# Moving the softmax row normalisation from Pool to the Vector engine, and redistributing the copies of transposed probabilities between Scalar and Vector

A Trainium2 kernel in raw Bass, reviewed for correctness before it was run.

## The reference

~~~python
import jax, jax.numpy as jnp
from jax import lax
import numpy as np
D_MODEL = 1024
BATCH = 1
SEQ = 1024
DEPTH = 1
DEC_BATCH = 8
DEC_SEQ = 4
PAST_LEN = 8192
PAGE_SIZE = 128
HEAD_DIM = 64
N_HEADS = 8
D_ATTN = N_HEADS * HEAD_DIM
D_CONV = D_MODEL - D_ATTN
CONV_WIDTH = 3
WINDOWS = (128, 512, 2048)
DILATIONS = (1, 4, 16)
MAX_WINDOW = max(WINDOWS)
Q_BLOCK = 128
D_IN = 3 * D_ATTN + 3 * D_CONV
D_FF = -(-8 * D_MODEL // (3 * 256)) * 256
RMS_EPS = 1e-6
ATTN_SCALE = HEAD_DIM ** -0.5
NEG_INF = -1e30
kernel_name = "hymba_longnet_shortconv_step"
def rms_norm(x, g):
    xf = x.astype(jnp.float32)
    y = xf * lax.rsqrt(jnp.mean(xf * xf, axis=-1, keepdims=True) + RMS_EPS)
    return (y * g.astype(jnp.float32)).astype(x.dtype)
def alibi_slopes():
    return jnp.exp2(-8.0 * jnp.arange(1, N_HEADS + 1, dtype=jnp.float32) / N_HEADS)
def _project(xn, w_in):
    b, t, _ = xn.shape
    z = xn @ w_in
    q, k, v, hc, gb, gc = jnp.split(
        z, [D_ATTN, 2 * D_ATTN, 3 * D_ATTN, 3 * D_ATTN + D_CONV, 3 * D_ATTN + 2 * D_CONV], axis=-1)
    heads = lambda a: a.reshape(b, t, N_HEADS, HEAD_DIM)
    return heads(q), heads(k), heads(v), hc, gb, gc
def _short_conv(u_ext, w_conv, t):
    acc = w_conv[0] * u_ext[:, 0:t]
    for i in range(1, CONV_WIDTH):
        acc = acc + w_conv[i] * u_ext[:, i:i + t]
    return acc
def _dilated_prompt(q, k, v, window, dilation, slopes):
    b, s, h, hd = q.shape
    nk = window // dilation
    n_sub = s // dilation
    nb = -(-n_sub // Q_BLOCK)
    lp = nb * Q_BLOCK
    def classes(a, front):
        a = a.reshape(b, n_sub, dilation, h, hd).transpose(0, 2, 1, 3, 4)
        return jnp.pad(a, ((0, 0), (0, 0), (front, lp - n_sub), (0, 0), (0, 0)))
    qb = classes(q, 0).reshape(b, dilation, nb, Q_BLOCK, h, hd)
    kidx = jnp.arange(nb)[:, None] * Q_BLOCK + jnp.arange(Q_BLOCK + nk)[None, :]
    kb = jnp.take(classes(k, nk), kidx, axis=2)
    vb = jnp.take(classes(v, nk), kidx, axis=2)
    s_qk = jnp.einsum('brnqhd,brnkhd->brnhqk', qb, kb) * ATTN_SCALE
    dist = jnp.arange(Q_BLOCK)[:, None] + nk - jnp.arange(Q_BLOCK + nk)[None, :]
    key_sub = kidx - nk
    valid = (dist >= 0)[None] & (dist <= nk)[None] & (key_sub >= 0)[:, None, :]
    bias = -slopes[:, None, None] * (dilation * dist).astype(jnp.float32)[None]
    s_qk = jnp.where(valid[None, None, :, None], s_qk + bias, NEG_INF)
    m = s_qk.max(-1)
    p = jnp.exp(s_qk - m[..., None])
    l = p.sum(-1)
    o = jnp.einsum('brnhqk,brnkhd->brnqhd', p, vb) / jnp.swapaxes(l, -1, -2)[..., None]
    def back(a):
        a = a.reshape((b, dilation, lp) + a.shape[4:])[:, :, :n_sub]
        return jnp.swapaxes(a, 1, 2).reshape((b, s) + a.shape[3:])
    return back(jnp.swapaxes(m, -1, -2)), back(jnp.swapaxes(l, -1, -2)), back(o)
def _dilated_sample(q, k_all, v_all, n_past, window, dilation, slopes):
    t = q.shape[1]
    nk = window // dilation
    j = jnp.arange(nk + 1)
    idx = n_past + jnp.arange(t)[:, None] - dilation * j[None, :]
    valid = idx >= 0
    idx = jnp.maximum(idx, 0)
    kg = k_all[:, idx]
    vg = v_all[:, idx]
    s_qk = (jnp.einsum('bthd,btjhd->bhtj', q, kg) * ATTN_SCALE
            - slopes[:, None, None] * (dilation * j).astype(jnp.float32))
    s_qk = jnp.where(valid, s_qk, NEG_INF)
    m = s_qk.max(-1)
    p = jnp.exp(s_qk - m[..., None])
    l = p.sum(-1)
    o = jnp.einsum('bhtj,btjhd->bthd', p, vg) / jnp.swapaxes(l, 1, 2)[..., None]
    return jnp.swapaxes(m, 1, 2), jnp.swapaxes(l, 1, 2), o
def _merge_branches(parts):
    m = jnp.stack([p[0] for p in parts])
    l = jnp.stack([p[1] for p in parts])
    o = jnp.stack([p[2] for p in parts])
    w = l * jnp.exp(m - m.max(0, keepdims=True))
    return (w[..., None] * o).sum(0) / w.sum(0)[..., None]
def _finish(x, attn_o, conv_o, w_out, norm_ffn_g, w_gate, w_up, w_down):
    b, t, _ = x.shape
    mix = jnp.concatenate([attn_o.reshape(b, t, D_ATTN).astype(x.dtype), conv_o], axis=-1)
    h = x + mix @ w_out
    hn = rms_norm(h, norm_ffn_g)
    return h + (jax.nn.silu(hn @ w_gate) * (hn @ w_up)) @ w_down
def _layer_prompt(x, norm_mix_g, w_in, w_conv, w_out, norm_ffn_g, w_gate, w_up, w_down):
    t = x.shape[1]
    xn = rms_norm(x, norm_mix_g)
    q, k, v, hc, gb, gc = _project(xn, w_in)
    slopes = alibi_slopes()
    qf, kf, vf = q.astype(jnp.float32), k.astype(jnp.float32), v.astype(jnp.float32)
    parts = [_dilated_prompt(qf, kf, vf, w, d, slopes) for w, d in zip(WINDOWS, DILATIONS)]
    attn_o = _merge_branches(parts)
    u = gc * hc
    u_ext = jnp.pad(u, ((0, 0), (CONV_WIDTH - 1, 0), (0, 0)))
    conv_o = gb * _short_conv(u_ext, w_conv, t)
    y = _finish(x, attn_o, conv_o, w_out, norm_ffn_g, w_gate, w_up, w_down)
    keep = min(MAX_WINDOW, t)
    return y, k[:, t - keep:], v[:, t - keep:], u_ext[:, -(CONV_WIDTH - 1):]
def _layer_sample(x, k_buf, v_buf, conv_buf, norm_mix_g, w_in, w_conv, w_out,
                  norm_ffn_g, w_gate, w_up, w_down):
    t = x.shape[1]
    xn = rms_norm(x, norm_mix_g)
    q, k, v, hc, gb, gc = _project(xn, w_in)
    slopes = alibi_slopes()
    n_past = k_buf.shape[1]
    k_all = jnp.concatenate([k_buf.astype(k.dtype), k], axis=1).astype(jnp.float32)
    v_all = jnp.concatenate([v_buf.astype(v.dtype), v], axis=1).astype(jnp.float32)
    qf = q.astype(jnp.float32)
    parts = [_dilated_sample(qf, k_all, v_all, n_past, w, d, slopes)
             for w, d in zip(WINDOWS, DILATIONS)]
    attn_o = _merge_branches(parts)
    u = gc * hc
    u_ext = jnp.concatenate([conv_buf.astype(u.dtype), u], axis=1)
    conv_o = gb * _short_conv(u_ext, w_conv, t)
    y = _finish(x, attn_o, conv_o, w_out, norm_ffn_g, w_gate, w_up, w_down)
    return y, k, v, u_ext[:, -(CONV_WIDTH - 1):]
def setup_inputs(seed: int = 0) -> dict:
    key = jax.random.key(seed)
    ks = jax.random.split(key, 16)
    f32 = jnp.float32
    n_buf = min(MAX_WINDOW, PAST_LEN)
    def nrm(k, shape, scale):
        return jax.random.normal(k, shape, f32) * scale
    return {
        'x_prompt': nrm(ks[0], (BATCH, SEQ, D_MODEL), 1.0),
        'x_sample': nrm(ks[1], (DEC_BATCH, DEC_SEQ, D_MODEL), 1.0),
        'state_attn_k': nrm(ks[2], (DEPTH, DEC_BATCH, n_buf, N_HEADS, HEAD_DIM), 1.0),
        'state_attn_v': nrm(ks[3], (DEPTH, DEC_BATCH, n_buf, N_HEADS, HEAD_DIM), 1.0),
        'state_conv': nrm(ks[4], (DEPTH, DEC_BATCH, CONV_WIDTH - 1, D_CONV), 1.0),
        'norm_mix_g': 1.0 + nrm(ks[5], (DEPTH, D_MODEL), 0.01),
        'w_in': nrm(ks[6], (DEPTH, D_MODEL, D_IN), D_MODEL ** -0.5),
        'w_conv': nrm(ks[7], (DEPTH, CONV_WIDTH, D_CONV), CONV_WIDTH ** -0.5),
        'w_out': nrm(ks[8], (DEPTH, D_ATTN + D_CONV, D_MODEL), (D_ATTN + D_CONV) ** -0.5),
        'norm_ffn_g': 1.0 + nrm(ks[9], (DEPTH, D_MODEL), 0.01),
        'w_gate': nrm(ks[10], (DEPTH, D_MODEL, D_FF), D_MODEL ** -0.5),
        'w_up': nrm(ks[11], (DEPTH, D_MODEL, D_FF), D_MODEL ** -0.5),
        'w_down': nrm(ks[12], (DEPTH, D_FF, D_MODEL), D_FF ** -0.5),
        'norm_final_g': 1.0 + nrm(ks[13], (D_MODEL,), 0.01),
    }
def reference(x_prompt, x_sample, state_attn_k, state_attn_v, state_conv, norm_mix_g, w_in,
              w_conv, w_out, norm_ffn_g, w_gate, w_up, w_down, norm_final_g):
    yp, ys = x_prompt, x_sample
    kp_l, vp_l, cp_l, ks_l, vs_l, cs_l = [], [], [], [], [], []
    for layer in range(DEPTH):
        yp, kp, vp, cp = _layer_prompt(yp, norm_mix_g[layer], w_in[layer], w_conv[layer],
                                       w_out[layer], norm_ffn_g[layer], w_gate[layer],
                                       w_up[layer], w_down[layer])
        ys, ks, vs, cs = _layer_sample(ys, state_attn_k[layer], state_attn_v[layer],
                                       state_conv[layer], norm_mix_g[layer], w_in[layer],
                                       w_conv[layer], w_out[layer], norm_ffn_g[layer],
                                       w_gate[layer], w_up[layer], w_down[layer])
        kp_l.append(kp); vp_l.append(vp); cp_l.append(cp)
        ks_l.append(ks); vs_l.append(vs); cs_l.append(cs)
    y_prompt = rms_norm(yp, norm_final_g)
    y_sample = rms_norm(ys, norm_final_g)
    new_k_prompt = jnp.stack(kp_l)
    new_v_prompt = jnp.stack(vp_l)
    new_conv_prompt = jnp.stack(cp_l)
    new_k_sample = jnp.stack(ks_l)
    new_v_sample = jnp.stack(vs_l)
    new_conv_sample = jnp.stack(cs_l)
    return (y_prompt, y_sample, new_k_prompt, new_v_prompt, new_conv_prompt,
            new_k_sample, new_v_sample, new_conv_sample)
_drawn_inputs = setup_inputs
def setup_inputs(seed=0):
    import zlib
    import numpy as np
    out = dict(_drawn_inputs(seed))
    spreads = {}
    factors = {'norm_mix_g': 3.827,
     'norm_ffn_g': 39.864,
     'norm_final_g': 30.028,
     'state_attn_k': 2.942,
     'state_attn_v': 3.572}
    for name, (base, spread) in spreads.items():
        noise = np.random.default_rng([zlib.crc32(name.encode()), seed]).standard_normal(out[name].shape)
        drawn = base * np.exp(spread * noise) if base else spread * noise
        out[name] = __import__('jax').numpy.asarray(drawn.astype(out[name].dtype))
    for name, factor in factors.items():
        out[name] = (out[name] * factor).astype(out[name].dtype)
    return out
~~~

## The kernel before

This version passed the check below.

Parts that the change does not touch are left out, as marked.

~~~python
from contextlib import ExitStack
import numpy as np
import concourse.bass as bass
from concourse import mybir
F32 = mybir.dt.float32
F32R = mybir.dt.float32r
I32 = mybir.dt.int32
I16 = mybir.dt.int16
ALU = mybir.AluOpType
ACT = mybir.ActivationFunctionType
AX = mybir.AxisListType
P = 128
D = 1024
KT = D // P
PROMPT = 1024
NB, NT = 8, 4
SAMP = NB * NT
TOK = PROMPT + SAMP
NC = 3
CH = TOK // NC
HEADS, HD = 8, 64
DA = HEADS * HD
PAST = 2048
FF = 2816
GROUPS = FF // (2 * P)
EPS = 1e-6
LN2, LN3 = float(np.log(2.0)), float(np.log(3.0))
MASKED = -1e30
SLOPE = [2.0 ** -(h + 1) for h in range(HEADS)]
FAR = 1536
KEYS = 4 * FAR // 16 + PAST - FAR
KBLK = KEYS // P
ROW = KEYS + SAMP
HALF = ROW // 2
QK_UNITS, V_UNITS, CONV_UNITS, OUT_UNITS, FFN_UNITS = 8, 4, 12, 8, 6 * GROUPS
UNITS = QK_UNITS + V_UNITS + CONV_UNITS + OUT_UNITS + FFN_UNITS
CONV0 = QK_UNITS + V_UNITS
OUT0 = CONV0 + CONV_UNITS
FFN0 = OUT0 + OUT_UNITS
RING = 3
STAGE = 2
QK_JOBS = QK_UNITS * NC
VT = PROMPT // P + 1
V_JOBS = 2 * VT
CONV_JOBS = CONV_UNITS * NC
IN_JOBS = QK_JOBS + V_JOBS + CONV_JOBS
def f32(ap):
    return ap.bitcast(F32)
def build(nc, xT, w, gains, taps, conv_state, state_k, state_v, yT, kT, v_out, conv_tail):
    with ExitStack() as ctx:
        def sb(name, shape, dt=F32):
            return ctx.enter_context(nc.sbuf_tensor(name, shape, dt))
        def sem(name):
            return ctx.enter_context(nc.semaphore(name))
        with nc.sbuf_tensor("late", [P, 2, KT, TOK], F32) as late:
# ... lines 56 to 63 left out
        with nc.sbuf_tensor("v_buf", [P, 2, 2048], F32) as v_buf:
# ... lines 65 to 77 left out
        gate_cell = sb("gate_cell", [P, 2])
        row_neg, row_sum, row_rec = (sb(n, [P, 8]) for n in ("row_neg", "row_sum", "row_rec"))
        k_s = sb("k_s", [P, 4, SAMP])
        v_s = sb("v_s", [SAMP, DA])
# ... lines 82 to 118 left out
        p_turn = [[v_buf[:, b, :].rearrange("p (k t) -> p k t", k=KT) for b in range(2)],
                  [late_p[:, 2048 * b:2048 * b + 2048].rearrange("p (k t) -> p k t", k=KT) for b in range(2)]]
        def prow(t, h):
            i = t % KT
            n = P * (i + 1)
            if i == 0:
                return out32[:, :, :].rearrange("p a t -> p (a t)")[:, 1024 + P * h:1024 + P * h + P]
            if i == 1:
                return s_turn[:, 2 * h:2 * h + 2, :].rearrange("p a t -> p (a t)")
            base, room = ((3840, 768), (0, 896), (1792, 1024))[(i - 2) % 3]
            return resid[:, base + room * h:base + room * h + n]
        ps = ctx.enter_context(nc.psum_tensor("ps", [P, 8, 512], F32))
        q_d = nc.dram_tensor("q_d", [4, P, TOK], F32).ap()
        consts_in = sem("consts_in")
        x_in = [sem(f"x_in{k}") for k in range(KT)]
        w_in = [sem(f"w_in{i}") for i in range(STAGE)]
        rows_stored = [sem(f"rows_stored{i}") for i in range(OUT_RING)]
        k_ld, v_ld = [sem("k_ld0"), sem("k_ld1")], [sem("v_ld0"), sem("v_ld1")]
        qk_in, v_in = [sem("qk_in0"), sem("qk_in1")], [sem("v_in0"), sem("v_in1")]
        x2_in = [sem(f"x2_in{k}") for k in range(KT)]
        y_out = sem("y_out")
        made = sem("made")
        w_split = sem("w_split")
        pool_chain = sem("pool_chain")
        pool_lo = sem("pool_lo")
        normed, last_ss = sem("normed"), sem("last_ss")
        conv_lo, q_zeroed = sem("conv_lo"), sem("q_zeroed")
        ss_done, ss_all = sem("ss_done"), sem("ss_all")
        job_done = sem("job_done")
        s_scored, s_turned, s_pv, s_chan = sem("s_scored"), sem("s_turned"), sem("s_pv"), sem("s_chan")
        scored, turned, pv_done = sem("scored"), sem("turned"), sem("pv_done")
        sq_done, root, hi_done = sem("sq_done"), sem("root"), sem("hi_done")
        job_copied, h_copied, conv_hi = sem("job_copied"), sem("h_copied"), sem("conv_hi")
        s_exped, s_copied = sem("s_exped"), sem("s_copied")
        exped, act_copied, mix_hi, v_kept = sem("exped"), sem("act_copied"), sem("mix_hi"), sem("v_kept")
        h_sq, silu_done, hid_hi = sem("h_sq"), sem("silu_done"), sem("hid_hi")
        dve_chain = sem("dve_chain")
        mean_sq, y_done, lo_done = sem("mean_sq"), sem("y_done"), sem("lo_done")
        kept, own_put = sem("kept"), sem("own_put")
        c_used, b_used, tail_done = sem("c_used"), sem("b_used"), sem("tail_done")
        tables_done = sem("tables_done")
        s_biased, s_weighed, s_kept, s_mixed = sem("s_biased"), sem("s_weighed"), sem("s_kept"), sem("s_mixed")
        biased, rec_done = sem("biased"), sem("rec_done")
        dve_copied, mix_lo = sem("dve_copied"), sem("mix_lo")
        h_done, h_ss = sem("h_done"), sem("h_ss")
        hidden, hid_lo, added = sem("hidden"), sem("hid_lo"), sem("added")
        block = ctx.enter_context(nc.Block())
        def norm_slot(which, i):
            return sq6[i % 6] if which == 0 else out32[:, 2 + i % 2, :]
        def cols(c):
            return slice(CH * c, CH * (c + 1))
        def fill_tiles(f):
            t, h, k0, nk = FILLS[f]
            return (p_turn[h][t // 2 % 2][:, k0:k0 + nk, P * (t % 2):P * (t % 2) + P],
                    ps[:, 4 + f % 3, 0:P * nk].rearrange("p (k t) -> p k t", k=nk))
        @block.sync
        def _(sp):
            def unit(u, slot=None):
                if slot is not None or u >= STAGE:
                    sp.wait_ge(w_split, 2 * (u - STAGE) + 2)
                s = u % STAGE if slot is None else slot
                sp.dma_start(w_stage[:, s, :], w[u]).then_inc(w_in[s], 16)
            unit(0)
            sp.dma_start(g_sb[:, :, :], gains).then_inc(consts_in, 16)
# ... lines 183 to 264 left out
            for g in (2, 3):
                unit(25 + g)
                sp.wait_ge(scored, KT * (g - 1))
                load_queries_keys(g)
                sp.wait_ge(pv_done, 4 * (g - 1))
                load_pair_values(g)
            sp.wait_ge(turned, fills_through(STEPS - 1))
            for k in range(KT):
                sp.dma_start(res[:, k, :], xT[:, k, :]).then_inc(x2_in[k], 16)
            for u in range(OUT0 + 3 + STAGE, 37):
                unit(u)
            with sp.Fori(0, 10) as it:
# ... lines 277 to 287 left out
        def _(pool):
# ... lines 289 to 293 left out
            def split(u, slot, stage, arrived, released, hi=None, lo=None):
                pool.wait_ge(w_in[stage], arrived)
                if released is not None:
                    pool.wait_ge(job_done, released)
                    pool.tensor_tensor(gate_cell[:, 0:1], ones[:, 0:1], ones[:, 0:1], ALU.mult)
                hi, lo = (w_hi[:, slot, :], w_lo[:, slot, :]) if hi is None else (hi, lo)
                pool.tensor_copy(hi, w_stage[:, stage, :]).then_inc(w_split, 1)
                pool.wait_ge(w_split, 2 * u + 1)
                pool.tensor_tensor(lo, w_stage[:, stage, :], f32(hi), ALU.subtract).then_inc(w_split, 1)
            def straight(u):
                if u in (CONV0 - 1, UNITS - 1):
                    split(u, None, u % STAGE, 16 * (u // STAGE + 1), None, last_hi, last_lo)
                    return
                split(u, u % RING, u % STAGE, 16 * (u // STAGE + 1), jobs_through(u - RING) if u >= RING else None)
            straight(0)
            pool.iota(row_i[:, 0:1], pattern=[[0, 1]], base=0, channel_multiplier=1)
            pool.iota(col_i[:, :], pattern=[[1, 16]], base=0, channel_multiplier=0)
            pool.iota(head_i, pattern=[[1, HEADS], [0, HD]], base=0, channel_multiplier=0)
            pool.iota(own_i[:, :, :], pattern=[[16, 2], [-1, SAMP]], base=0, channel_multiplier=0)
            pool.iota(key_i[:, 0:KEYS - PAST + FAR], pattern=[[-16, FAR // 16], [-1, NT]], base=PAST, channel_multiplier=0)
            pool.iota(key_i[:, KEYS - PAST + FAR:], pattern=[[-1, PAST - FAR]], base=PAST - FAR, channel_multiplier=0)
            pool.iota(age_i[:, :], pattern=[[-1, 1024]], base=896, channel_multiplier=1).then_inc(made, 1)
            pool.memset(q_blk[:, :, :, :], 0.0).then_inc(q_zeroed, 1)
            straight(1)
            straight(2)
            for i in range(1, NC * KT, 2):
                c, k = divmod(i, KT)
                pool.wait_ge(hi_done, i + 1)
                pool.tensor_tensor(act_lo[:, k, cols(c)], norm_slot(0, i), f32(act_hi[:, k, cols(c)]),
                                   ALU.subtract).then_inc(pool_lo, 1)
            def conv_low(p):
                pool.wait_ge(conv_hi, p + 1)
                pool.tensor_tensor(pair_lo[:, p, :], acc_c, f32(pair_hi[:, p, :]), ALU.subtract).then_inc(conv_lo, 1)
            for u in range(3, OUT0 + 1):
                straight(u)
                if u >= CONV0 + 5 and (u - CONV0 - 5) % 3 == 0:
                    conv_low((u - CONV0 - 5) // 3)
            def normalise(t):
                pool.wait_ge(rec_done, t + 1)
                for h in range(2):
                    x = 2 * (t % 4) + h
                    pool.tensor_scalar(prow(t, h), prow(t, h), row_rec[:, x:x + 1], None, ALU.mult).then_inc(normed, 1)
            normalise(0)
            normalise(1)
            conv_low(3)
            for t in range(2, STEPS):
                normalise(t)
                if t == KT:
                    straight(OUT0 + 1)
                if t == 2 * KT:
                    straight(OUT0 + 2)
            def hidden_low(it, u):
                g, half = lows_behind(u)
                if g is None:
                    return
                for i in range(NC * half, NC * half + NC):
                    f, c = divmod(i, NC)
                    pool.wait_ge(hid_hi, 12 * it + 6 * g + i + 1)
                    pool.tensor_tensor(pair_lo[:, 2 * (g % 2) + f, cols(c)], silu[:, f, cols(c)],
                                       f32(pair_hi[:, 2 * (g % 2) + f, cols(c)]), ALU.subtract).then_inc(hid_lo, 1)
            pool.wait_ge(pv_done, STEPS // 2)
            for u in range(OUT0 + 3, FFN0 + 16):
                straight(u)
                hidden_low(0, u)
            with pool.Fori(0, 4) as it:
                for s in range(12):
                    u = FFN0 + 16 + s
                    split(12 * it + u, u % RING, u % STAGE, 96 * it + 16 * (u // STAGE + 1),
                          72 * it + jobs_through(u - RING))
                    hidden_low(it, u)
            straight(UNITS - 2)
            hidden_low(0, UNITS - 2)
            straight(UNITS - 1)
            for j, (n, c) in enumerate(LAST_ORDER):
                pool.wait_ge(h_sq, NC * KT + j + 1)
                if n == 0:
                    pool.tensor_copy(ssum[:, cols(c)], sq6[j % 6]).then_inc(last_ss, 1)
                else:
                    pool.wait_ge(last_ss, j)
                    pool.tensor_tensor(ssum[:, cols(c)], ssum[:, cols(c)], sq6[j % 6], ALU.add).then_inc(last_ss, 1)
        @block.tensor
        def _(pe):
# ... lines 376 to 460 left out
            def scores(t):
# ... lines 462 to 470 left out
                if t:
                    pe.wait_ge(biased, 2 * t)
                for half in range(1 if n <= 512 else 2):
                    width = min(n - 512 * half, 512)
                    for h in range(2):
                        r = slice(HD * h, HD * h + HD)
                        mm = pe.matmul(ps[:, 2 * h + half, 0:width], st_q[g % 2][r, P * i:P * i + P],
                                       st_k[g % 2][r, 512 * half:512 * half + width], start=True, stop=True)
                mm.then_inc(scored, 1)
            def turn(t):
                for f in range(fills_through(t - 1), fills_through(t)):
                    h, k0, nk = FILLS[f][1:]
                    if f >= 3:
                        copied, n = copies(f - 3)
                        pe.wait_ge((act_copied, dve_copied)[copied], n)
                    pe.wait_ge(normed, 2 * t + h + 1)
                    for k in range(nk):
                        mm = pe.transpose(ps[:, 4 + f % 3, P * k:P * k + P],
                                          prow(t, h)[:, P * (k0 + k):P * (k0 + k) + P], ident[:, :])
                    mm.then_inc(turned, 1)
            def values(u, part):
# ... lines 492 to 508 left out
            def out_job(j):
                n, c = OUT_ORDER[j]
                unit_ready(OUT0 + n)
                if j < 2:
                    pe.wait_ge(biased, 2 * STEPS)
                if j >= 6:
                    pe.wait_ge(h_done, j - 5)
                if j == 2:
                    pe.wait_ge(act_copied, copied_through(STEPS - 1, 0))
                    pe.wait_ge(dve_copied, copied_through(STEPS - 1, 1))
                for i, k in enumerate((4, 5, 6, 7, 0, 1, 2, 3)):
                    hi, lo = (act_hi, act_lo) if k < 4 else (pair_hi, pair_lo)
                    if k == 3 and n == 0:
                        pe.wait_ge(mix_lo, STEPS // 2 - 2 + c)
                    mm = three_pass(ps[:, j % 6, 0:CH], (OUT0 + n) % RING, k, slice(P * k, P * k + P),
                                    hi[:, k % 4, cols(c)], lo[:, k % 4, cols(c)], i == 0, i == KT - 1)
                mm.then_inc(job_done, 1)
# ... lines 526 to 531 left out
            for cj in range(CONV_JOBS):
# ... lines 533 to 536 left out
                tile_job(conv_bank(cj), c, n % RING)
                if cj == 1:
                    sample_turn(0)
                if cj == 3:
                    pe.wait_ge(job_copied, QK_JOBS + V_JOBS)
                    sample_own_values(0)
                if cj in VALUES_BEHIND:
                    sample_values(VALUES_BEHIND.index(cj))
                for m in range(4):
                    if cj == LATE_SCORES_BEHIND[m]:
                        sample_scores(4 + m)
                if cj == 16:
                    sample_channels(0)
                if cj == 17:
                    sample_turn(1)
                if cj == 19:
                    sample_own_values(1)
                if cj in LATE_VALUES_BEHIND:
                    sample_values(KBLK + LATE_VALUES_BEHIND.index(cj))
                if cj == 31:
                    sample_channels(1)
                if cj == 32:
                    scores(0)
                if cj == 33:
                    scores(1)
            pe.wait_ge(h_copied, 12)
            pe.wait_ge(c_used, 12)
            pe.wait_ge(b_used, 12)
            for t in range(2, STEPS):
                scores(t)
                turn(t - 2)
                if t >= 4:
                    values((t - 4) // 2, t % 2)
            pe.wait_ge(conv_lo, 4)
            pe.wait_ge(s_mixed, 2)
            turn(STEPS - 2)
            values(STEPS // 2 - 2, 0)
            out_job(0)
            turn(STEPS - 1)
            values(STEPS // 2 - 2, 1)
            out_job(1)
            values(STEPS // 2 - 1, 0)
            values(STEPS // 2 - 1, 1)
            def sum_of_squares(which, c):
                pe.wait_ge((h_ss, last_ss)[which], chunk_end(which, c))
                if which == 0 and c == 2:
                    pe.wait_ge(mean_sq, NC + 1)
                bank = 6 + c % 2 if which == 0 else c
# ... lines 585 to 608 left out
            def down(it, g, last=False):
# ... lines 610 to 616 left out
                for i in range(NC * KT):
# ... lines 618 to 623 left out
                    for f in range(2):
                        hi, lo = (last_hi, last_lo) if last and f else (w_hi[:, (u0 + f) % RING], w_lo[:, (u0 + f) % RING])
                        hi, lo = hi[:, P * n:P * n + P], lo[:, P * n:P * n + P]
                        out = ps[:, 6 + i % 2, 0:CH]
# ... lines 628 to 631 left out
                    mm.then_inc(job_done, 1)
                    if last and i in LAST_SUMS_BEHIND:
                        sum_of_squares(1, LAST_SUMS_BEHIND.index(i))
                if last:
# ... lines 636 to 643 left out
        def _(act):
# ... lines 645 to 712 left out
            def exponential(t, h):
                x = 2 * (t % 4) + h
                act.wait_ge(biased, 2 * t + h + 1)
                act.activation(prow(t, h), prow(t, h), ACT.Exp, scale=-1.0, bias=row_neg[:, x:x + 1],
                               accum_out=row_sum[:, x:x + 1]).then_inc(exped, 1)
            def turned_copies(t, h):
                for f in range(fills_through(t - 1), fills_through(t)):
                    if copies(f)[0] == 0 and FILLS[f][1] == h:
                        act.wait_ge(turned, f + 1)
                        if t >= 4:
                            act.wait_ge(pv_done, t // 2 - 1)
                        copy(*fill_tiles(f)).then_inc(act_copied, 1)
            def mixed_high(u):
                g, q = u // 4, 256 * (u % 4)
                act.wait_ge(pv_done, u + 1)
                copy(act_hi[:, g, q:q + 256], ps[:, 7, 0:256]).then_inc(mix_hi, 1)
            for t in range(STEPS + 2):
                if t % 2 == 0 and t >= 6:
                    mixed_high((t - 6) // 2)
                for h in range(2):
# ... lines 733 to 740 left out
            def square(which, j):
                n, c = H_ORDERS[which][j]
                act.wait_ge(h_done, NC * KT * which + j + 1)
                if j >= 6:
                    act.wait_ge((h_ss, last_ss)[which], j - 5)
                act.activation(sq6[j % 6], res[:, n, cols(c)], ACT.Square).then_inc(h_sq, 1)
            for j in range(NC * KT):
# ... lines 748 to 777 left out
        def _(dve):
            chain = Chain(dve, dve_chain)
            def count_steps(out, age, age_n, n_i, a, b, scale):
# ... lines 781 to 787 left out
                yield chain(dve.tensor_tensor(a, a, b, ALU.add))
                yield chain(dve.scalar_tensor_tensor(a, age, 0.0, a, ALU.is_ge, ALU.mult))
                yield chain(dve.tensor_scalar(b, a, 0.0, MASKED * scale, ALU.is_equal, ALU.mult))
                yield chain(dve.tensor_scalar(out, a, 2.0, LN2 * scale, ALU.is_equal, ALU.mult))
                yield chain(dve.tensor_tensor(out, out, b, ALU.add))
                yield chain(dve.tensor_scalar(b, a, 3.0, LN3 * scale, ALU.is_equal, ALU.mult))
                yield chain(dve.tensor_tensor(out, out, b, ALU.add))
            def row_constants():
# ... lines 796 to 798 left out
                chain(dve.tensor_copy(row_f[:, 1:4], row_i[:, 1:4]))
                chain(dve.tensor_scalar(slope_i[:, :], row_f[:, 3:4], -2.0 ** 23, 129 * 2.0 ** 23, ALU.mult, ALU.add))
                chain(dve.tensor_scalar(slope_n[:, :], slope_i[:, :].bitcast(F32), -1.0, None, ALU.mult))
                chain(dve.tensor_scalar(head_mask[:, :, :], head_i, row_f[:, 3:4], None, ALU.is_equal))
                chain(dve.tensor_scalar(sel_t[:, :], col_i[:, :], row_f[:, 1:2], None, ALU.is_equal))
            def key_steps():
# ... lines 805 to 809 left out
                yield chain(dve.tensor_scalar(ok, own, turn, None, ALU.is_le))
                yield chain(dve.scalar_tensor_tensor(own, own, 1.0, ok, ALU.add, ALU.mult))
                yield chain(dve.tensor_scalar(own, own, 1.0, None, ALU.subtract))
                yield chain(dve.tensor_copy(key_t, key_age))
                yield from count_steps(key_bias, key_age, key_t, key_n, key_a, key_b, 8.0)
                yield chain(dve.scalar_tensor_tensor(key_bias, key_age, slope_n[:, 0:1], key_bias, ALU.mult, ALU.add))
            def table_steps():
                yield from key_steps()
                yield from count_steps(count8, age_i[:, :], age_i[:, :], work[:, 2048:2560].bitcast(I16),
                                       work[:, 0:1024], work[:, 1024:2048], 8.0)
            def mean_square(which, c):
# ... lines 821 to 824 left out
                bank = 6 + c % 2 if which == 1 else c
                dve.tensor_scalar(rstd[:, cols(c)], ps[:, bank, 0:CH], 1.0 / D, EPS, ALU.mult, ALU.add).then_inc(mean_sq, 1)
            def normal(which, c, k, dst):
                if k == 0:
                    dve.wait_ge(root, NC * which + c + 1)
                    chain(dve.reciprocal(rstd[:, cols(c)], rstd[:, cols(c)]))
                dve.scalar_tensor_tensor(dst, res[:, k, cols(c)], g_sb[:, which, k:k + 1], rstd[:, cols(c)],
                                         ALU.mult, ALU.mult).then_inc(y_done, 1)
            def norm(which, c):
                def low(i):
                    k = i % KT
                    if which == 0 and k % 2:
                        return
                    dve.wait_ge(hi_done, NC * KT * which + i + 1)
                    dve.tensor_tensor(act_lo[:, k, cols(c)], norm_slot(which, i), f32(act_hi[:, k, cols(c)]),
                                      ALU.subtract).then_inc(lo_done, 1)
                for k in range(KT):
                    i = KT * c + k
                    if which == 0 and i >= 6:
                        dve.wait_ge((lo_done, pool_lo)[k % 2], i // 2 - 2)
                    elif which and i >= 2:
                        dve.wait_ge(lo_done, LOWS + i - 1)
                    normal(which, c, k, norm_slot(which, i))
# ... lines 848 to 865 left out
            for j in range(QK_JOBS + V_JOBS):
                dve.wait_ge(job_copied, j + 1)
                src = out32[:, j % OUT_RING, :]
                if j < QK_JOBS and QK_ORDER[j][1] == NC - 1:
                    n = QK_ORDER[j][0]
                    if n == 0:
# ... lines 872 to 900 left out
            def sample_weighed(b):
# ... lines 902 to 904 left out
                dve.scalar_tensor_tensor(o_b, ps[:, 2, :], s_rec[:, b:b + 1],
                                         head_mask[:, :, :].rearrange("p h d -> p (h d)"), ALU.mult,
                                         ALU.mult).then_inc(s_weighed, 1)
            def sample_kept(b):
                dve.wait_ge(s_chan, b + 1)
                dve.tensor_copy(o_s[:, :, 16 * b:16 * b + 16],
                                ps[:, 2, 0:64].rearrange("p (n t) -> p n t", n=4)).then_inc(s_kept, 1)
            def conv_gated(p):
                for c in range(NC):
# ... lines 914 to 917 left out
                    if c < NC - 1:
                        dve.tensor_tensor(u_c[:, 2 + CH * c:2 + CH * c + CH], gate, h_c[:, cols(c)],
                                          ALU.mult).then_inc(c_used, 1)
                    else:
                        n = CH - SAMP
                        chain(dve.tensor_tensor(u_c[:, 2 + CH * c:2 + PROMPT], gate[:, 0:n], h_c[:, CH * c:PROMPT], ALU.mult))
                        dve.tensor_tensor(u_s[:, :, 2:6], gate[:, n:CH].rearrange("p (b t) -> p b t", b=NB),
                                          h_c[:, PROMPT:].rearrange("p (b t) -> p b t", b=NB),
                                          ALU.mult).then_inc(c_used, 1)
                chain(dve.tensor_copy(u_s[:, :, 0:2], cst_sb[:, p, :, :]))
                dve.wait_ge(c_used, NC * p + NC)
            def conv_taps(p):
# ... lines 930 to 932 left out
                for k in range(3):
                    w_k = taps_sb[:, p, k:k + 1]
                    for acc, u in ((acc_c[:, 0:PROMPT], u_c[:, k:k + PROMPT]), (acc_s, u_s[:, :, k:k + NT])):
                        if k == 0:
                            chain(dve.tensor_scalar(acc, u, w_k, None, ALU.mult))
                        else:
                            chain(dve.scalar_tensor_tensor(acc, u, w_k, acc, ALU.mult, ALU.add))
                chain(dve.tensor_copy(tail_sb[:, p, 0:2], u_c[:, PROMPT:PROMPT + 2]))
                dve.tensor_copy(tail_sb[:, p, 2:18].rearrange("p (b t) -> p b t", b=NB), u_s[:, :, 4:6]
                                ).then_inc(tail_done, 1)
            def conv_out(p, c):
                cj = 9 * p + 2 * NC + c
                dve.wait_ge(job_done, QK_JOBS + V_JOBS + cj + 1)
                dve.tensor_tensor(acc_c[:, cols(c)], ps[:, conv_bank(cj), 0:CH], acc_c[:, cols(c)],
                                  ALU.mult).then_inc(b_used, 1)
            def head_bias(g, h):
                chain(dve.scalar_tensor_tensor(bias_h[h][g % 2], age_i[:, :], -8.0 * SLOPE[2 * g + h], count8,
                                               ALU.mult, ALU.add))
            def biased_scores(t, h):
                i, x = t % KT, 2 * (t % 4) + h
                n = P * (i + 1)
                dve.tensor_tensor_reduce(
                    prow(t, h), ps[:, 2 * h:2 * h + 2, :].rearrange("p a b -> p (a b)")[:, 0:n],
                    bias_h[h][t // KT % 2][:, 896 - P * i:1024], -HD ** -0.5, 3e38, ALU.add, ALU.min,
                    row_neg[:, x:x + 1]).then_inc(biased, 1)
            def reciprocals(t):
                x = 2 * (t % 4)
                dve.wait_ge(exped, 2 * t + 2)
                dve.reciprocal(row_rec[:, x:x + 2], row_sum[:, x:x + 2]).then_inc(rec_done, 1)
            def turned_copies(t):
                for f in range(fills_through(t - 1), fills_through(t)):
                    if copies(f)[0] == 1:
                        dve.wait_ge(turned, f + 1)
                        if t >= 4:
                            dve.wait_ge(pv_done, t // 2 - 1)
                        dve.tensor_copy(*fill_tiles(f)).then_inc(dve_copied, 1)
            def mixed_low(u):
                g, q = u // 4, 256 * (u % 4)
                dve.wait_ge(mix_hi, u + 1)
                dve.tensor_tensor(act_lo[:, g, q:q + 256], ps[:, 7, 0:256], f32(act_hi[:, g, q:q + 256]),
                                  ALU.subtract).then_inc(mix_lo, 1)
            def step(t):
                if t < STEPS:
                    dve.wait_ge(scored, t + 1)
                    if last_use(t) is not None:
                        dve.wait_ge(turned, fills_through(last_use(t)))
                    biased_scores(t, 0)
                if 1 <= t <= STEPS:
                    reciprocals(t - 1)
                if t < STEPS:
                    biased_scores(t, 1)
                if t % 2 == 0 and t >= 6:
                    mixed_low((t - 6) // 2)
                if t >= 2:
                    turned_copies(t - 2)
                if t < STEPS - KT and t % KT in (3, 4):
                    if t == 3:
                        dve.wait_ge(conv_lo, 4)
                    head_bias(t // KT + 1, t % KT - 3)
            sample_biased(0)
            conv_gated(0)
            conv_taps(0)
            put_own(6)
            put_own(7)
            conv_out(0, 0)
            conv_out(0, 1)
            conv_out(0, 2)
            conv_gated(1)
            conv_taps(1)
            sample_weighed(0)
            sample_biased(1)
            sample_kept(0)
            conv_out(1, 0)
            conv_out(1, 1)
            conv_out(1, 2)
            conv_gated(2)
            conv_taps(2)
            conv_out(2, 0)
            conv_out(2, 1)
            conv_out(2, 2)
            sample_weighed(1)
            conv_gated(3)
            conv_taps(3)
            head_bias(0, 0)
            head_bias(0, 1)
            sample_kept(1)
            conv_out(3, 0)
            step(0)
            conv_out(3, 1)
            step(1)
            conv_out(3, 2)
            dve.wait_ge(job_done, IN_JOBS)
            dve.wait_ge(s_kept, 2)
            dve.tensor_copy(act_hi[:, 0:4, PROMPT:TOK], o_s[:, :, :]).then_inc(s_mixed, 1)
            dve.wait_ge(s_mixed, 1)
            dve.tensor_tensor(act_lo[:, 0:4, PROMPT:TOK], o_s[:, :, :], f32(act_hi[:, 0:4, PROMPT:TOK]),
                              ALU.subtract).then_inc(s_mixed, 1)
            for t in range(2, STEPS + 2):
                step(t)
            mixed_low(STEPS // 2 - 2)
            mixed_low(STEPS // 2 - 1)
            def add_product(which, j):
                n, c = H_ORDERS[which][j]
                dve.wait_ge(job_done, (OUT_JOB0, LAST_JOB0)[which] + j + 1)
                if which == 0:
                    dve.wait_ge(x2_in[n], 16)
                bank = j % 6 if which == 0 else 6 + j % 2
# ... lines 1040 to 1059 left out
            def hidden_of(it, g, first=False):
                job = OUT_JOB0 + 24 + 6 if first else 72 * it + FFN_JOB0 + 36 * g + 6
                for i in range(6):
# ... lines 1063 to 1065 left out
                    dve.tensor_tensor(silu[:, f, cols(c)], ps[:, 3 * f + c, 0:CH], silu[:, f, cols(c)],
                                      ALU.mult).then_inc(hidden, 1)
            hidden_of(0, 0, first=True)
            with dve.Fori(0, 5) as it:
# ... lines 1070 to 1103 left out
QK_ORDER = [(n, c) for c in range(NC) for n in (0, 1)] + [(n, c) for n in range(2, QK_UNITS) for c in range(NC)]
OUT_ORDER = [(n, c) for c in range(NC) for n in (0, 1)] + [(n, c) for n in range(2, OUT_UNITS - 3) for c in range(NC)] + [
    (n, c) for c in range(NC) for n in range(OUT_UNITS - 3, OUT_UNITS)]
LAST_ORDER = [(n, c) for c in range(NC) for n in range(KT)]
FIRST_GATES = [(f, c) for c in range(NC) for f in range(2)]
H_ORDERS = [OUT_ORDER, LAST_ORDER]
CONV_RING = 5
OUT_RING = 4
IN_BANK = 2
STEPS = 4 * KT
FIRST_KEYS_BEHIND = [1, 2]
SCORES_BEHIND = [1, 2, 9, 14]
LATE_SCORES_BEHIND = [4, 4, 9, 12]
VALUES_BEHIND = [3, 5, 7, 9, 10, 11, 13]
LATE_VALUES_BEHIND = [19, 20, 21, 22, 23, 25, 26]
# ... lines 1119 to 1121 left out
LOWS = NC * KT // 2
SUMS_BEHIND = [18, 22]
LAST_SUMS_BEHIND = [11, 19]
def chunk_end(which, c):
    return max(j for j, (n, cc) in enumerate(H_ORDERS[which]) if cc == c) + 1
def jobs_through(u):
    if u < QK_UNITS:
        return QK_ORDER.index((u, NC - 1)) + 1
    if u < CONV0:
        return QK_JOBS + VT * ((u - QK_UNITS) // 2 + 1)
    if u < OUT0:
        return QK_JOBS + V_JOBS + NC * (u - CONV0 + 1)
    if u < FFN0:
        return IN_JOBS + OUT_ORDER.index((u - OUT0, NC - 1)) + 1
    if u < FFN0 + 2:
        return IN_JOBS + len(OUT_ORDER) + FIRST_GATES.index((u - FFN0, NC - 1)) + 1
    if u < FFN0 + 4:
        return IN_JOBS + NC * (u - OUT0 + 1)
    g, s = divmod(u - FFN0 - 4, 6)
    base = OUT_JOB0 + 24 + 12 + 36 * g
    return base + (NC * (s + 1) if s < 4 else 36)
def lows_behind(u):
    if u in (FFN0 + 5, FFN0 + 6):
        return 0, u - FFN0 - 5
    g, s = divmod(u - FFN0 - 3, 6)
    return (g, s) if g >= 1 and s < 2 else (None, None)
def conv_bank(cj):
    return 3 + cj % CONV_RING
def kept_through(j):
    return sum((2 if n < 4 else 1) for n, c in QK_ORDER[:j + 1] if c == NC - 1)
ROWS_STORED = [len(range(s, QK_JOBS + V_JOBS, OUT_RING)) for s in range(OUT_RING)]
def fills():
    out = []
    for t in range(STEPS):
        i = t % KT
        out += [(t, h, 0, min(i + 1, 4)) for h in range(2)]
        if i >= 4:
            out += [(t, h, 4, i - 3) for h in range(2)]
    return out
FILLS = fills()
def fills_through(t):
    return sum(1 for f in FILLS if f[0] <= t)
def copies(f):
    by = 1 if FILLS[f][2] else 0
    return by, sum(1 for g in FILLS[:f + 1] if (1 if g[2] else 0) == by)
def copied_through(t, by):
    return sum(1 for f in FILLS if f[0] <= t and (1 if f[2] else 0) == by)
def last_use(t):
    i = t % KT
    back = t - KT if i < 2 else t - 3 if i >= 5 else t - {2: 5, 3: 5, 4: 5}[i]
    return back if back >= 0 else None
def weight_units(w_in, w_out, w_gate, w_up, w_down):
    def tile(w, c):
        return w[:, c:c + P].reshape(KT, P, P).transpose(1, 0, 2).reshape(P, 1024)
    def wide(w, c, half):
        return w[512 * half:512 * half + 512, c:c + 256].reshape(4, P, 256).transpose(1, 0, 2).reshape(P, 1024)
    def gates(g):
        return [tile(w_gate, 256 * g), tile(w_gate, 256 * g + P), tile(w_up, 256 * g), tile(w_up, 256 * g + P)]
    def downs(g):
        return [w_down[256 * g + P * f:256 * g + P * f + P, :] for f in range(2)]
    units = [tile(w_in, P * n) for n in range(8)]
    units += [wide(w_in, 2 * DA + 256 * vb, half) for vb in range(2) for half in range(2)]
    for p in range(4):
        units += [tile(w_in, 3 * DA + off + P * p) for off in (0, 2 * (D - DA), D - DA)]
    units += [tile(w_out, P * n) for n in range(KT)]
    units += gates(0)
    for g in range(1, GROUPS):
        units += gates(g) + downs(g - 1)
# ... lines 1190 to 1195 left out
def kernel(x_prompt, x_sample, state_attn_k, state_attn_v, state_conv, norm_mix_g, w_in, w_conv, w_out,
# ... lines 1197 to 1214 left out
    args = [nc.dram_tensor(f"in_{n}", v.shape, F32, kind="ExternalInput").ap() for n, v in arrays.items()]
    args += [nc.dram_tensor(f"out_{n}", s, F32, kind="ExternalOutput").ap() for n, s in outs.items()]
# ... lines 1217 to 1228 left out
~~~

## The change

The prompt-attention pipeline scales each probability row on the Vector engine, right after its reciprocal, instead of on Pool, so Pool is free to split the next output weights. To pay for the added Vector work, the Scalar engine takes over the second-half copies of head 0, and Vector keeps only those of head 1. The first two score steps move one convolution job later, and the last sample result is evacuated from its bank earlier, so that the tensor engine waits less.

~~~diff
--- before.py
+++ after.py
@@ -140,9 +140,9 @@
         made = sem("made")
         w_split = sem("w_split")
         pool_chain = sem("pool_chain")
         pool_lo = sem("pool_lo")
-        normed, last_ss = sem("normed"), sem("last_ss")
+        last_ss = sem("last_ss")
         conv_lo, q_zeroed = sem("conv_lo"), sem("q_zeroed")
         ss_done, ss_all = sem("ss_done"), sem("ss_all")
         job_done = sem("job_done")
         s_scored, s_turned, s_pv, s_chan = sem("s_scored"), sem("s_turned"), sem("s_pv"), sem("s_chan")
@@ -157,9 +157,9 @@
         kept, own_put = sem("kept"), sem("own_put")
         c_used, b_used, tail_done = sem("c_used"), sem("b_used"), sem("tail_done")
         tables_done = sem("tables_done")
         s_biased, s_weighed, s_kept, s_mixed = sem("s_biased"), sem("s_weighed"), sem("s_kept"), sem("s_mixed")
-        biased, rec_done = sem("biased"), sem("rec_done")
+        biased, rec_done, normed = sem("biased"), sem("rec_done"), sem("normed")
         dve_copied, mix_lo = sem("dve_copied"), sem("mix_lo")
         h_done, h_ss = sem("h_done"), sem("h_ss")
         hidden, hid_lo, added = sem("hidden"), sem("hid_lo"), sem("added")
         block = ctx.enter_context(nc.Block())
@@ -327,22 +327,12 @@
             for u in range(3, OUT0 + 1):
                 straight(u)
                 if u >= CONV0 + 5 and (u - CONV0 - 5) % 3 == 0:
                     conv_low((u - CONV0 - 5) // 3)
-            def normalise(t):
-                pool.wait_ge(rec_done, t + 1)
-                for h in range(2):
-                    x = 2 * (t % 4) + h
-                    pool.tensor_scalar(prow(t, h), prow(t, h), row_rec[:, x:x + 1], None, ALU.mult).then_inc(normed, 1)
-            normalise(0)
-            normalise(1)
             conv_low(3)
-            for t in range(2, STEPS):
-                normalise(t)
-                if t == KT:
-                    straight(OUT0 + 1)
-                if t == 2 * KT:
-                    straight(OUT0 + 2)
+            pool.wait_ge(scored, KT)
+            straight(OUT0 + 1)
+            straight(OUT0 + 2)
             def hidden_low(it, u):
                 g, half = lows_behind(u)
                 if g is None:
                     return
@@ -554,11 +544,11 @@
                 if cj in LATE_VALUES_BEHIND:
                     sample_values(KBLK + LATE_VALUES_BEHIND.index(cj))
                 if cj == 31:
                     sample_channels(1)
-                if cj == 32:
+                if cj == 33:
                     scores(0)
-                if cj == 33:
+                if cj == 34:
                     scores(1)
             pe.wait_ge(h_copied, 12)
             pe.wait_ge(c_used, 12)
             pe.wait_ge(b_used, 12)
@@ -958,8 +948,13 @@
             def reciprocals(t):
                 x = 2 * (t % 4)
                 dve.wait_ge(exped, 2 * t + 2)
                 dve.reciprocal(row_rec[:, x:x + 2], row_sum[:, x:x + 2]).then_inc(rec_done, 1)
+            def normalise(t):
+                dve.wait_ge(rec_done, t + 1)
+                for h in range(2):
+                    x = 2 * (t % 4) + h
+                    dve.tensor_scalar(prow(t, h), prow(t, h), row_rec[:, x:x + 1], None, ALU.mult).then_inc(normed, 1)
             def turned_copies(t):
                 for f in range(fills_through(t - 1), fills_through(t)):
                     if copies(f)[0] == 1:
                         dve.wait_ge(turned, f + 1)
@@ -980,8 +975,10 @@
                 if 1 <= t <= STEPS:
                     reciprocals(t - 1)
                 if t < STEPS:
                     biased_scores(t, 1)
+                if 1 <= t <= STEPS:
+                    normalise(t - 1)
                 if t % 2 == 0 and t >= 6:
                     mixed_low((t - 6) // 2)
                 if t >= 2:
                     turned_copies(t - 2)
@@ -1011,12 +1008,12 @@
             conv_out(2, 1)
             conv_out(2, 2)
             sample_weighed(1)
             conv_gated(3)
+            sample_kept(1)
             conv_taps(3)
             head_bias(0, 0)
             head_bias(0, 1)
-            sample_kept(1)
             conv_out(3, 0)
             step(0)
             conv_out(3, 1)
             step(1)
@@ -1160,13 +1157,15 @@
     return out
 FILLS = fills()
 def fills_through(t):
     return sum(1 for f in FILLS if f[0] <= t)
+def by_vector(fill):
+    t, h, k0, nk = fill
+    return int(k0 > 0 and h == 1)
 def copies(f):
-    by = 1 if FILLS[f][2] else 0
-    return by, sum(1 for g in FILLS[:f + 1] if (1 if g[2] else 0) == by)
+    return by_vector(FILLS[f]), sum(1 for g in FILLS[:f + 1] if by_vector(g) == by_vector(FILLS[f]))
 def copied_through(t, by):
-    return sum(1 for f in FILLS if f[0] <= t and (1 if f[2] else 0) == by)
+    return sum(1 for f in FILLS if f[0] <= t and by_vector(f) == by)
 def last_use(t):
     i = t % KT
     back = t - KT if i < 2 else t - 3 if i >= 5 else t - {2: 5, 3: 5, 4: 5}[i]
     return back if back >= 0 else None
~~~

## The check

The check is the build for the chip, then a run in the instruction-level simulator with its race detector on. The run must end, and the outputs must be finite and agree with the reference within bounds. The ways it can end:

A. it passes
B. a data race: two accesses to the same memory (SBUF, PSUM or DRAM) that nothing orders, a PSUM bank conflict among them
C. a semaphore race: a wait that different increments can meet, or an increment or clear that is not ordered with a wait and can change what the wait sees
D. deadlock or hang: instructions wait on each other for ever, whether the build finds the cycle, the simulator stops, or the run times out
E. NaN or inf turns up in an output or on the way
F. wrong values: finite, but they differ from the reference by more than the check allows
G. a read of memory that was never written or still holds another tile's data, or an access out of bounds
H. the build refuses the kernel: no space, an operand or instruction that the hardware rules do not allow, or a check of the builder such as low-precision accumulation
I. the chip stops the program with an error

## The review, before the run

**Normalisation on Vector.** `normalise(t)` runs in `step(t + 1)` after `reciprocals(t)`.
- That reciprocal waited for `exped` 2t+2, so both rows are written by then. `dve.wait_ge(rec_done, t + 1)` covers `row_rec`.
- `normed` gains two per step, 64 in all. `turn(t)` waits for 2t+h+1, and the last pair comes from `step(32)`, before `mixed_low(13)`. Safe.
- A row is overwritten only after the `last_use` wait on `turned`. `row_sum` and `row_neg` rotate over four steps and stay behind `exped` and `biased`. Safe.

**Pool.** `scored` reaches 8 without units 25 and 26.
- Both units are staged from `w_split` values that `straight(24)` already reached.
- SP's `unit(27)` needs `w_split` 52 and `unit(28)` needs 54. Pool supplies both before its `pv_done` wait. No cycle.

**Score placement.** `scores(0)` follows job 33 and `scores(1)` follows job 34.
- `scores(1)` waits for `biased` 2, from `step(0)`, which needs only job 33 and `scored` 1. No cycle.
- `sample_kept(1)` now follows `conv_gated(3)`, which needs job 32. `sample_channels(1)` is issued after job 31. Bank 2 is read out earlier than before.

**Transposed copies: the place that deserves the least trust.** Fills for a step with i >= 4 are listed as a=(h0,k0=0), b=(h1,k0=0), c=(h0,k0=4), d=(h1,k0=4).
- The old rule gave Scalar a and b. The new `by_vector` gives Scalar a, b and c, and Vector only d.
- `copies(f)` numbers them in list order: a is n+1, b is n+2, c is n+3.
- Scalar does not execute in that order. Its `turned_copies(t, h)` filters on `FILLS[f][1] == h`, and its caller runs `for h in range(2)`. Head 0 gives a and c, then head 1 gives b. The increments therefore arrive as a, c, b.

With numbers: steps 0 to 3 make fills 0–7, all Scalar's, so `act_copied` is 8. Step 4 makes fills 8–11. Scalar copies 8 (count 9), then 10 (count 10), then 9 (count 11).

Fill 12, the first of step 5, reuses the bank of fill 9: 4 + 9%3 = 4 + 12%3 = 4. Its guard is `copies(9)` = (0, 10), so `pe.wait_ge(act_copied, 10)`. That is met once fill 10 is copied, while fill 9 still sits unread in bank 4.

Other waits do not close the gap:
- Fill 12 needs `normed` 11, from `normalise(5)` in `step(6)`. That implies `exped` 12, which is Scalar's trip 5. Fill 9 is copied in trip 6.
- `scores(7)`, ahead of `turn(5)`, needs `biased` 14. That is Vector work that does not wait for Scalar's copy of fill 9.
- Vector reaches its own fill 11 copy only after `normalise(5)`, and that is a different bank.

So the tensor engine's transpose into bank 4 and Scalar's read of bank 4 have no order. Per the Trainium skill's PSUM page, two engines on one bank and quadrant at once is a collision, and colliding reads return wrong data. Here the bytes themselves also overlap. The same gap recurs after every later step with i >= 4 that has a successor.

Fill 13 waits for count 11, which does mean all three copies are done. `copied_through` totals in `out_job` are consistent. The mismatch is between b and c only.

**Deadlock.** Scalar's early wait for c needs only transposes that precede it on the tensor engine, guarded by earlier copies. None found.

**Semaphore race.** `act_copied` is incremented by one engine in program order. The value is well defined but means the wrong copy.

**Numerics and shapes.** The scaling is the same arithmetic, and `fill_tiles` is unchanged.

Chances: A 5, B 86, C 2, D 2, E 0.5, F 3, G 0.5, H 0.5, I 0.5.

Forecast: B

## The result

The version failed with a data race.

~~~text
PsumBankConflict: PSUM bank conflict (core 0): PE WRITE(ps) and the earlier Activation READ(ps) both use PSUM bank 4, partitions 0-31, and nothing orders them: the earlier instruction is Activation instruction #128 and engine PE is only synchronized with Activation instructions through #126. Two engines may not access one 2048-byte PSUM bank within the same 32-partition quadrant at the same time, reads included and whether or not their bytes overlap (here partitions 0-127 on Activation and 0-127 on PE): the bank is one single-ported RAM per partition and the hardware does not arbitrate. On trn2 the NEFF runs to completion and NRT reports TRAINIUM_NC_ERROR_TYPE_PSUM_COLLISION (NRT_EXEC_COMPLETED_WITH_ERR, code 1004), a colliding read can return corrupted data and a colliding Activation or DVE write is mostly dropped; measured for every pairing of a PE write, an Activation read or write and a DVE read or write in one block, clean across quadrants and across banks. Order the two with a semaphore wait, or put them on different banks. (neuron-cc's scheduler fences such pairs, in a pass concourse does not run; Tile serializes the accesses to each PSUM bank.)
Prior Instruction I-10356 : ACT Activation wait:S[pv_done]>=1 out=[dt.float32@late_set+4224:[[16896, 128], [256, 4], [1, 128]]] in=[dt.float32@ps_set+2048:[[4096, 128], [1, 512]], 0, 1, 0] func=ActivationFunctionType.Copy  update:S[act_copied]++1
Current Instruction I-3444 :  PE Matmult wait:S[normed]>=11 out=[dt.float32@ps_set+2048:[[4096, 128], [1, 128]]] in=[dt.float32@ident_set:[[128, 128], [1, 128]], dt.float32@resid_set+3840:[[8448, 128], [1, 128]]] start_tensor_calc=True stop_tensor_calc=True is_transpose=True tile_size=(128, 128) tile_position=(0, 0) 
~~~

## The repair

A later version passed the same check. Against the failing version:

~~~diff
--- before.py
+++ after.py
@@ -1145,21 +1145,20 @@
 def conv_bank(cj):
     return 3 + cj % CONV_RING
 def kept_through(j):
     return sum((2 if n < 4 else 1) for n, c in QK_ORDER[:j + 1] if c == NC - 1)
 ROWS_STORED = [len(range(s, QK_JOBS + V_JOBS, OUT_RING)) for s in range(OUT_RING)]
 def fills():
     out = []
     for t in range(STEPS):
         i = t % KT
-        out += [(t, h, 0, min(i + 1, 4)) for h in range(2)]
-        if i >= 4:
-            out += [(t, h, 4, i - 3) for h in range(2)]
+        for h in range(2):
+            out += [(t, h, k, min(i + 1 - k, 4)) for k in range(0, i + 1, 4)]
     return out
 FILLS = fills()
 def fills_through(t):
     return sum(1 for f in FILLS if f[0] <= t)
 def by_vector(fill):
     t, h, k0, nk = fill
     return int(k0 > 0 and h == 1)
 def copies(f):
     return by_vector(FILLS[f]), sum(1 for g in FILLS[:f + 1] if by_vector(g) == by_vector(FILLS[f]))
~~~

## Why

**The fault.** Two orders disagree: the order in which `copies(f)` numbers the Scalar engine's copies, and the order in which that engine makes them. The lines are

`return int(k0 > 0 and h == 1)`

and, unchanged, the filter in Scalar's `turned_copies(t, h)`:

`if copies(f)[0] == 0 and FILLS[f][1] == h:`

`copies(f)` counts in `FILLS` order. For a step with i >= 4 the old `fills()` lists (h0, k0=0), (h1, k0=0), (h0, k0=4), (h1, k0=4). Before the change Scalar owned the first two, so taking head 0 and then head 1 matched the list. Vector owned the last two and walked the list without a head filter. After the change Scalar owns the first three. Its filter makes it copy first, third, second.

**The arithmetic.**
- Steps 0 to 3 give fills 0 to 7, all Scalar's, so `act_copied` is 8.
- Step 4 gives fills 8 to 11. Scalar copies fill 8 (count 9), fill 10 (count 10), fill 9 (count 11).
- Fill 12 is the first of step 5. It takes bank 4 + 12 % 3 = 4, which fill 9 used.
- Its guard is `copies(9)`, which is (0, 10). So `pe.wait_ge((act_copied, dve_copied)[copied], n)` passes at count 10, after fill 10's copy and before fill 9's.

**The tool's message.** The PE instruction waits on `S[normed]>=11`, which is 2t + h + 1 for t = 5, h = 0. It reads `resid_set+3840`, which is `prow(5, 0)`: base 3840, room 768 times 0. That is fill 12. The Scalar read takes 512 elements at `ps_set+2048`, a full four-block fill in bank 4, under `S[pv_done]>=1`, which fits t // 2 - 1 for t = 4. Its destination lies in `late_set`. `p_turn[0]` is cut from `v_buf` and `p_turn[1]` from `late_p`, which by its name is part of `late`, so it is head 1: fill 9. PE is synchronised only through #126 and the read is #128. That agrees with #126 being fill 10's copy, with one instruction between, probably an exponential. The caller's lines are left out, so this identification is inferred.

**The repair.** It reorders `FILLS`:

`for h in range(2):`
`out += [(t, h, k, min(i + 1 - k, 4)) for k in range(0, i + 1, 4)]`

A four-fill step now lists head 0's two halves, then head 1's two. Scalar owns the first three and executes them in exactly that order. Fill 9 becomes (4, 0, 4, 1), its guard is still count 10, and Scalar's tenth increment is now that very copy. Fill 12's wait therefore covers the bank it takes.

This is a cure, not a silencing. No check is removed, and the existing wait regains its meaning. The block counts are unchanged: min(i + 1, 4) for k = 0 and i - 3 for k = 4. PE's `turn` and the banks in `fill_tiles` follow the new list, so they stay consistent. The repair has no unrelated lines.

**Not settled.** The message names one conflict. By the same count, the first fill after each later four-fill step has the same weak guard, but the waits in `values` are left out and no run shows those trips. The move of `normalise` to Vector, the new score placement and the earlier `sample_kept(1)` survive unchanged in the version that passed.

## On a chip

It could do harm on a chip. The Trainium skill's PSUM page reports that a tensor-engine write and a ScalarE read on one bank and quadrant at the same time raise a collision error and give the reader wrong data. Apart from the bank rule, the code lets fill 12 overwrite fill 9's values before Scalar has copied them; how often the timing would open that window on silicon is not shown.

## The review in hindsight

The forecast was right, and the deciding step was to write out both orders: "`copies(f)` numbers them in list order: a is n+1, b is n+2, c is n+3", against "The increments therefore arrive as a, c, b." Carrying real numbers through to fill 12, bank 4 and count 10 then gave the very pair the tool reported, including `normed` 11.

It also asked whether some other wait closed the gap (`normed`, `biased`, Vector's own copies) before it settled on a race.

Two statements rest on less than they claim. "Fill 9 is copied in trip 6" depends on Scalar's caller, whose lines are left out; the loop bound `STEPS + 2` only suggests it. "The same gap recurs after every later step with i >= 4 that has a successor" was not worked out against the waits in `values`, also left out, and the run shows only the first case. Neither affects the outcome.

## What to carry to other kernels

A wait for count n on a counting semaphore covers a particular buffer only if the increment that releases that buffer, or one that is ordered after that release, is among those that bring the semaphore to n. A count taken from a list can miss it when the producer works in another order. When work moves from one engine to another, write out the new owner's real execution order, filters and nested loops included, beside the list that the counts are taken from. Totals can still agree while an intermediate count stands for the wrong item, so check the wait for each reused PSUM bank and not only the final one.
